# A change to a kernel

A Trainium2 kernel in Tile for eight cores. Each change is traced through the code before it is run; then its result is given, and at the end why.

## The inputs

From the reference program:

~~~python
D_MODEL = 1024
BATCH = 1
SEQ = 512
DEPTH = 1
MEM_LEN = 256
ML_HEADS = 4
ML_DQK = 64
ML_DV = 128
ML_CONV = 4
ML_CHUNK = 64
ML_W = ML_HEADS * ML_DV
ML_QK_W = 2 * ML_HEADS * ML_DQK
RW_HEADS = 8
RW_DH = 64
RW_W = RW_HEADS * RW_DH
RW_DECAY_LORA = 64
RW_AAA_LORA = 64
RW_GATE_LORA = 128
RW_IN_W = 3 * RW_W + RW_DECAY_LORA + RW_AAA_LORA + RW_GATE_LORA
RW_SIZES = (RW_W, RW_W, RW_W, RW_DECAY_LORA, RW_AAA_LORA, RW_GATE_LORA)
RW_GN_EPS = 64e-5
CA_HEADS = 4
CA_DH = 128
CA_W = CA_HEADS * CA_DH
N_BRANCH = 3
IN_SIZES = (ML_QK_W, ML_W, ML_W, ML_HEADS, ML_HEADS, RW_IN_W, CA_W, N_BRANCH * D_MODEL)
D_IN = sum(IN_SIZES)
N_EXPERTS = 32
TOP_K = 4
D_FF = 1024
SWIGLU_LIMIT = 7.0
SWIGLU_ALPHA = 1.702
MOE_BLOCK = 128
DN_ALPHA = (2 * DEPTH) ** 0.25
DN_BETA = (8 * DEPTH) ** -0.25
LN_EPS = 1e-5
kernel_name = 'hybrid_mlstm_rwkv7_xattn_moe_deepnorm'
~~~

The reference program's inputs, by name, type and shape, before any split over the cores:

~~~text
x: bfloat16 [1, 512, 1024]
mem: bfloat16 [1, 256, 1024]
ln_in_g: bfloat16 [1024]
ln_in_b: bfloat16 [1024]
mem_ln_g: bfloat16 [1024]
mem_ln_b: bfloat16 [1024]
w_in: bfloat16 [1, 1024, 6920]
ml_conv_w: bfloat16 [1, 4, 512]
ml_conv_b: bfloat16 [1, 512]
ml_ig_b: bfloat16 [1, 4]
ml_fg_b: bfloat16 [1, 4]
ml_norm_g: bfloat16 [1, 512]
rw_mu: bfloat16 [1, 1792]
rw_w0: bfloat16 [1, 512]
rw_w_up: bfloat16 [1, 64, 512]
rw_a0: bfloat16 [1, 512]
rw_a_up: bfloat16 [1, 64, 512]
rw_g_up: bfloat16 [1, 128, 512]
rw_kk: bfloat16 [1, 512]
rw_ka: bfloat16 [1, 512]
rw_rk: bfloat16 [1, 8, 64]
rw_ln_g: bfloat16 [1, 512]
rw_ln_b: bfloat16 [1, 512]
ca_w_kv: bfloat16 [1, 1024, 1024]
gate_b: bfloat16 [1, 3072]
w_br_ml: bfloat16 [1, 512, 1024]
w_br_rw: bfloat16 [1, 512, 1024]
w_br_ca: bfloat16 [1, 512, 1024]
w_o: bfloat16 [1, 1024, 1024]
ln1_g: bfloat16 [1, 1024]
ln1_b: bfloat16 [1, 1024]
router_w: bfloat16 [1, 1024, 32]
router_b: bfloat16 [1, 32]
w_gu: bfloat16 [1, 32, 1024, 2048]
b_gu: bfloat16 [1, 32, 2048]
w_dn: bfloat16 [1, 32, 1024, 1024]
b_dn: bfloat16 [1, 32, 1024]
ln2_g: bfloat16 [1, 1024]
ln2_b: bfloat16 [1, 1024]
~~~

## The kernel

This version passes the check below. Parts that the changes do not touch are left out, as marked.

~~~python
from contextlib import ExitStack
import numpy as np
import ml_dtypes
import concourse.bass as bass
import concourse.tile as tile
from concourse import mybir
BF = mybir.dt.bfloat16
F32 = mybir.dt.float32
H = mybir.dt.float16
AF = mybir.ActivationFunctionType
OP = mybir.AluOpType
AX = mybir.AxisListType
ALL8 = ("core_a", "core_b", "hbm")
GROUPS = [list(range(8))]
P = 128
ALPHA = 2.0 ** 0.25
CAP = 128
EM05 = float(np.exp(-0.5))
def input_shard_spec():
    s = {}
    for n in ("rw_w0", "rw_a0", "rw_kk", "rw_ka", "rw_ln_g", "rw_ln_b", "ml_norm_g"):
        s[n] = (None, ALL8)
    for n in ("rw_w_up", "rw_a_up", "rw_g_up"):
        s[n] = (None, None, ALL8)
    s["rw_rk"] = (None, ALL8, None)
    for n in ("w_gu", "w_dn"):
        s[n] = (None, ALL8, None, None)
    for n in ("b_gu",):
        s[n] = (None, ALL8, None)
    return s
def bcast(ap, dim, n):
    shape = list(ap.shape)
    shape[dim] = n
    return ap.broadcast_to(shape)
def _consts():
    i = np.arange(128)
    ident = np.eye(128)
# ... lines 38 to 40 left out
    iota = np.tile(i[None, :], (128, 1)).astype(np.float64)
    a = np.arange(64)
    us = np.tile((a[:, None] < a[None, :]).astype(np.float64), (2, 1))
    ui = np.tile((a[:, None] <= a[None, :]).astype(np.float64), (2, 1))
    ls = np.tile((a[:, None] > a[None, :]).astype(np.float64), (2, 1))
    i64 = np.tile(np.eye(64), (2, 1))
# ... lines 47 to 59 left out
def kernel(tc, ins, outs):
    nc = tc.nc
    V, S, G, T, SY = nc.vector, nc.scalar, nc.gpsimd, nc.tensor, nc.sync
# ... lines 63 to 68 left out
    with tc.sbuf_pool(name="cst", bufs=1) as cst, tc.psum_pool(name="ps", bufs=4) as psp, tc.sbuf_pool(name="exp", bufs=3) as expool, ExitStack() as stk2:
        def ps(shape, dt=F32):
            return psp.tile(shape, dt, name="ps", tag="ps")
        def pm(shape, dt=F32):
            return psp.tile(shape, dt, name="pm", tag="pm", bufs=3)
        def pq(shape, dt=F32):
            return psp.tile(shape, dt, name="pq", tag="pq", bufs=1)
        S.preload_act_table_set("natural_log_exp_and_others")
        C = cst.tile([128, arr.shape[1]], BF, name="C")
        def cc(n):
            o, w = off[n]
            return C[:, o:o + w]
        ones = cc("ones")
        kc = cst.tile([P, 3], F32, name="kc")
        for i, c in enumerate((1e-5, 64e-5, -0.5)):
            G.memset(kc[:, i:i + 1], c)
        identH = cst.tile([128, 128], H, name="identH")
        ident = identH[:]
        x1 = cst.tile([P, 512], F32, name="x1")
        XG = cst.tile([P, 4, 1024], H, name="XG")
        GG = cst.tile([P, 4, 32], H, name="GG")
        xs = cst.tile([64, 1056], H, name="xs")
        hsf = cst.tile([P, 128], F32, name="hsf")
        HF = (slice(0, 64), slice(64, 128))
        def load_expert(e, part, pool, after):
            w = pool.tile([P, 8192], BF, name="gr", tag="gr")
            st = 512 if part == 2 else 2048
            G.tensor_copy(out=w[0:1, 0:8192:st], in_=bcast(after, 1, 8192 // st))
            if part < 2:
                v = w[:].rearrange("p (k n) -> p k n", k=4)
                for q in range(2):
                    SY.dma_start(out=v[:, 2 * q:2 * q + 2, :], in_=ins["w_gu"][0, e, 512 * part + 256 * q:512 * part + 256 * q + 256, :].rearrange("(k p) n -> p k n", p=128))
            else:
                v = w[:].rearrange("p (k n) -> p k n", k=8)
                for q in range(2):
                    SY.dma_start(out=v[:, :, 512 * q:512 * q + 512], in_=ins["w_dn"][0, e, :, 512 * q:512 * q + 512].rearrange("(k p) n -> p k n", p=128))
            return v
        def half_rows(pool, name, src, eng=G):
            t = pool.tile([P, 512], BF, name=name)
            for n in range(2):
                eng.dma_start(out=t[HF[n], :], in_=bcast(src[512 * n:512 * n + 512].rearrange("(o n) -> o n", o=1), 0, 64))
            return t
        def half_ln(pool, x, g, b, name, dst=None):
            dst = x if dst is None else dst
            st = pool.tile([P, 6], F32, name=name + "st")
            mv = pool.tile([P, 2], F32, name=name + "mv")
            ms = pool.tile([P, 2], F32, name=name + "ms")
            V.bn_stats(out=st[:], in_=x[:])
            V.bn_aggr(out=mv[:], in_=st[:])
            V.scalar_tensor_tensor(mv[:, 1:2], mv[:, 0:1], mv[:, 0:1], mv[:, 1:2], OP.mult, OP.add)
            p_st = ps([P, 2])
            T.matmul(p_st[:], lhsT=hsf[:], rhs=mv[:], start=True, stop=True)
            V.tensor_copy(out=ms[:], in_=p_st[:])
            V.scalar_tensor_tensor(dst[:], x[:], ms[:, 0:1], g[:], OP.subtract, OP.mult)
            V.scalar_tensor_tensor(ms[:, 1:2], ms[:, 0:1], ms[:, 0:1], ms[:, 1:2], OP.mult, OP.subtract)
            S.activation(ms[:, 1:2], ms[:, 1:2], AF.Ln, bias=kc[:, 0:1], scale=-1.0)
            S.activation(ms[:, 1:2], ms[:, 1:2], AF.Exp, scale=-0.5)
            return ms[:, 1:2]
        with tc.sbuf_pool(name="mix", bufs=1) as mp:
# ... lines 128 to 131 left out
            def wt(n):
                if wcur[1] + 8 * n > 4096:
                    wcur[0] = mp.tile([P, 4096], BF, name="W", tag="w8", bufs=3)
                    wcur[1] = 0
                o = wcur[1]
                wcur[1] += 8 * n
                return wcur[0][:, o:o + 8 * n].rearrange("p (k n) -> p k n", k=8)
            xn = mp.tile([P, 4, 1024], H, name="xn", tag="x8", bufs=2)
            xr = mp.tile([P, 4, 1024], BF, name="xr", tag="x8", bufs=2)
            for t in range(4):
                (SY, S)[t % 2].dma_start(out=xr[:, t, :], in_=ins["x"][0, t * 128:(t + 1) * 128, :])
            prA = mp.tile([16, 128], BF, name="prA")
# ... lines 144 to 146 left out
            V.tensor_copy(out=identH[:], in_=cc("ident"))
            def wload(tile_ap, c0, n, eng=SY, src=win):
                eng.dma_start(out=tile_ap, in_=src[:, bass.ds(c0, n)].rearrange("(k p) n -> p k n", p=128))
            prB = mp.tile([12, 128], BF, name="prB")
# ... lines 151 to 158 left out
            prC = mp.tile([23, 128], BF, name="prC")
# ... lines 160 to 169 left out
            gb = mp.tile([1, 384], BF, name="gb")
# ... lines 171 to 175 left out
            wup = mp.tile([P, 64], BF, name="wup")
            SY.dma_start(out=wup[0:64, :], in_=ins["rw_w_up"][0])
            SY.dma_start(out=wup[64:128, :], in_=ins["rw_a_up"][0])
            wgup = mp.tile([P, 64], BF, name="wgup")
# ... lines 180 to 192 left out
            memr = mp.tile([P, 2, 1024], BF, name="memr", tag="m4", bufs=3)
# ... lines 194 to 196 left out
            wcv = mp.tile([P, 8, 64], BF, name="wcv")[:]
# ... lines 198 to 205 left out
            def params(pr, n, name, ps=ps):
                pf = mp.tile([P, n], F32, name=name)
                pp = ps([P, n], BF)
                T.transpose(pp[:], pr[:], cc("ident")[0:n, 0:n])
                V.tensor_copy(out=pf[:], in_=pp[:])
                return pf
            def power(ap, e, src=None, **kw):
                S.activation(ap, ap if src is None else src, AF.Ln, **kw)
                S.activation(ap, ap, AF.Exp, scale=e)
            def sigmoid(dst, src, tmp, scale=-1.0, post=None, **kw):
                S.activation(tmp, src, AF.Exp, scale=scale, **kw)
                S.activation(tmp, tmp, AF.Ln, bias=1.0)
                S.activation(dst, tmp, AF.Exp, scale=-1.0, **({} if post is None else dict(bias=post)))
            def rows_bcast(name, src, n, dt=BF, parts=64):
                t = mp.tile([parts, n], dt, name=name, tag="t2" if n == 1024 else name, bufs=3 if n == 1024 else 1)
                G.dma_start(out=t[:], in_=bcast(src.rearrange("(o n) -> o n", o=1), 0, parts))
                return t
            def stats(src, np_, nt, name):
                st = mp.tile([np_, nt, 2, 6], F32, name=name + "st")
                mv = mp.tile([np_, nt, 2], F32, name=name + "mv")
                rs = mp.tile([np_, nt], F32, name=name + "rs")
                for t in range(nt):
                    for h in range(2):
                        V.bn_stats(out=st[:, t, h, :], in_=src(t)[:, 512 * h:512 * h + 512])
                    V.bn_aggr(out=mv[:, t, :], in_=st[:, t, :, :])
                power(rs[:], -0.5, src=mv[:, :, 1], bias=kc[0:np_, 0:1])
                return mv, rs
            def norm_T(src, nt, mv, rs, dst, g8, b8, xn, ps=ps):
                for t in range(nt):
                    V.tensor_scalar(xn[:, t, :], src(t), mv[:, t, 0:1], rs[:, t:t + 1], OP.subtract, OP.mult)
                transp(nt, dst, g8, b8, xn, ps)
# ... lines 237 to 249 left out
            xT = mp.tile([P, 8, 513], H, name="xT")
# ... lines 251 to 253 left out
            xstat = mp.tile([P, 4], F32, name="xstat")
# ... lines 255 to 273 left out
            xoT = mp.tile([P, 8, 64], H, name="xoT")
            G.tensor_scalar(xoT[:].rearrange("p k (t c) -> p k t c", t=4), xT[:, :, 1:513].rearrange("p k (t c) -> p k t c", t=4)[:, :, :, bass.ds(pid * 16, 16)], ALPHA, None, OP.mult)
            pf = params(prB, 12, "pfB")
            omm = mp.tile([P, 5], F32, name="omm")
            V.tensor_scalar(omm[:], pf[:, 0:5], -1.0, 1.0, OP.mult, OP.add)
            hb = mp.tile([P, 3], F32, name="hb")
# ... lines 280 to 282 left out
            def proj(w, n, ps=ps):
                p_ = ps([n, 512])
                for k in range(8):
                    lastP[0] = T.matmul(p_[:], lhsT=w[:, k, :], rhs=xc(k), start=(k == 0), stop=(k == 7))
                return p_
            HS = (slice(0, 64), slice(64, 128))
            def fr(name):
                return rp.tile([P, 256], F32, name=name, tag="fr", bufs=11)
            def hr(name, dt=H):
                return rp.tile([P, 256], dt, name=name, tag="hr", bufs=12)
# ... lines 293 to 295 left out
            hml, hca = [mp.tile([64, 8, 64], H, name=n) for n in ("hml", "hca")]
            def shift_full(dst, p_, mcol):
                tmp = rp.tile([P, 512], F32, name="shtmp", tag="fs", bufs=2)
                S.activation(tmp[:], p_[:], AF.Identity, scale=omm[:, mcol:mcol + 1])
                V.scalar_tensor_tensor(dst[:, 1:512], p_[:, 0:511], pf[:, mcol:mcol + 1], tmp[:, 1:512], OP.mult, OP.add)
                V.tensor_copy(out=dst[:, 0:1], in_=tmp[:, 0:1])
            def proj_half(j):
                p_ = ps([P, 257])
                for k in range(8):
                    for h in range(2):
                        T.matmul(p_[HS[h], :], lhsT=wrkv[j][:, k, :], rhs=xT[:, k, 256 * h:256 * h + 257], start=(k == 0), stop=(k == 7))
                tmp = fr("tmp")
                S.activation(tmp[:], p_[:, 1:257], AF.Identity, scale=omm[:, j:j + 1])
                dst = hr("rkv")
                V.scalar_tensor_tensor(dst[:], p_[:, 0:256], pf[:, j:j + 1], tmp[:], OP.mult, OP.add)
                return dst
            wa = rp.tile([P, 512], H, name="wa", tag="wg2", bufs=2)
            gd = rp.tile([P, 512], H, name="gd", tag="wg2", bufs=2)
# ... lines 314 to 326 left out
            th = rp.tile([P, 512], F32, name="th", tag="fs", bufs=2)
            sigmoid(th[0:64], wa[0:64, :], th[0:64], scale=-2.0)
            V.tensor_scalar(wa[0:64, :], th[0:64], 2.0, -1.0, OP.mult, OP.add)
            def up(w, x_, r):
                p_ = ps([P, 256])
                for h in range(2):
                    T.matmul(p_[HS[h], :], lhsT=w[r, :], rhs=x_[r, 256 * h:256 * h + 256], start=True, stop=True)
                return p_
            p_z = up(wup, wa, HS[0])
            p_a = up(wup, wa, HS[1])
# ... lines 337 to 353 left out
            S.activation(Ein[:], cu[:], AF.Exp, scale=-1.0)
            c4 = lambda ap: ap.rearrange("p (j i) -> p j i", j=4)
            Etl = fr("Etl")
            G.tensor_tensor(c4(Etl[:]), bcast(c4(cu[:])[:, :, 63:64], 2, 64), c4(cu[:]), OP.subtract)
# ... lines 358 to 363 left out
            KR = rp.tile([P, 4, 2, 64], BF, name="KR")
# ... lines 365 to 373 left out
            EL = rp.tile([P, 4], F32, name="EL")
            G.tensor_copy(out=EL[:], in_=c4(Ein[:])[:, :, 63])
            DI = fr("DI")
            G.tensor_tensor(c4(DI[:]), bcast(cc("i64").unsqueeze(1), 1, 4), bcast(EL[:].unsqueeze(2), 2, 64), OP.mult)
            CH = [(HS[h], j) for j in range(4) for h in range(2)]
            def ck(j):
                return slice(64 * j, 64 * j + 64)
            def bc(ap, n):
                return bcast(ap.unsqueeze(1), 1, n)
            def m64(name, tag=None, bufs=1):
                return rp.tile([P, 4, 64], H, name=name, tag=tag or name, bufs=bufs)
# ... lines 385 to 389 left out
            AB = rp.tile([P, 4, 2, 64], H, name="AB")
            AK = rp.tile([P, 4, 2, 64], H, name="AK")
# ... lines 392 to 394 left out
            PT = m64("PT", "PT", 2)
# ... lines 396 to 402 left out
            tok = rp.tile([P, 3, 4, 64], H, name="tok")
            RH = rp.tile([P, 4, 2, 64], H, name="RH")
            S.copy(out=tok[:], in_=p_t[:, 1:4])
            S.copy(out=RH[:, :, 0, :], in_=p_t[:, 0])
            B, BT = N1[:], AB[:, :, 0, :]
            for lv in range(5):
# ... lines 409 to 413 left out
                if lv < 4:
# ... lines 415 to 417 left out
                    nBT = m64("nBT", "nBT", 2)
                    S.copy(out=nBT[:], in_=p2[:])
                p3 = ps([P, 4, 64])
                for h, j in CH:
# ... lines 422 to 424 left out
                PT, B = PTn, nB[:]
                if lv < 4:
                    BT = nBT[:]
# ... lines 428 to 430 left out
            for h, j in CH:
                T.matmul(psX[h, j], lhsT=AK[h, j, 0, :], rhs=tok[h, 2, j, :], start=True, stop=True)
            S.copy(out=RH[:, :, 1, :], in_=psX[:])
            psW = ps([P, 4, 2, 64])
            for h, j in CH:
                T.matmul(psW[h, j], lhsT=PT[h, j], rhs=RH[h, j], start=True, stop=True)
            Wn = rp.tile([P, 4, 2, 64], H, name="Wn")
            V.tensor_scalar(Wn[:], psW[:], -1.0, None, OP.mult)
            psM, psQ = ps([P, 4, 2, 64]), ps([P, 4, 2, 64])
            for h, j in CH:
                T.matmul(psM[h, j, 0, :], lhsT=Wn[h, j, 0, :], rhs=tok[h, 0, j, :], start=True, stop=True)
                T.matmul(psM[h, j, 1, :], lhsT=tok[h, 0, j, :], rhs=Wn[h, j, 1, :], start=True, stop=False)
                T.matmul(psM[h, j, 1, :], lhsT=tok[h, 1, j, :], rhs=tok[h, 2, j, :], start=False, stop=True)
            for h, j in CH:
                T.matmul(psQ[h, j, 0, :], lhsT=Wn[h, j, 0, :], rhs=AB[h, j, 1, :], start=True, stop=True)
                T.matmul(psQ[h, j, 1, :], lhsT=Wn[h, j, 1, :], rhs=AB[h, j, 1, :], start=True, stop=False)
                T.matmul(psQ[h, j, 1, :], lhsT=tok[h, 2, j, :], rhs=AK[h, j, 1, :], start=False, stop=True)
            MT, QT, St = m64("MT"), m64("QT"), m64("St")
            Nn, O0 = fr("Nn"), fr("O0")
            V.tensor_tensor(MT[:], psM[:, :, 0, :], c4(DI[:]), OP.add)
            S.copy(out=c4(Nn[:]), in_=psM[:, :, 1, :])
            V.tensor_tensor(QT[:], psQ[:, :, 0, :], KR[:, :, 1, :], OP.add)
            S.copy(out=c4(O0[:]), in_=psQ[:, :, 1, :])
            G.memset(St[0:64, 0, :], 0.0)
            psO = ps([P, 4, 64])
            for j in range(8):
                h, i = HS[j // 4], j % 4
                if j < 7:
                    nx = St[HS[(j + 1) // 4], (j + 1) % 4, :]
                    if j == 0:
                        V.tensor_copy(out=nx, in_=psM[h, i, 1, :])
                    else:
                        pS = ps([P, 64])
                        T.matmul(pS[h, :], lhsT=MT[h, i, :], rhs=St[h, i, :], start=True, stop=True)
                        V.tensor_tensor(nx, pS[h, :], c4(Nn[:])[h, i, :], OP.add)
                T.matmul(psO[h, i, :], lhsT=St[h, i, :], rhs=QT[h, i, :], start=True, stop=True)
            gdt = rp.tile([P, 512], F32, name="gdt", tag="fs", bufs=2)
            sigmoid(gd[:], gd[:], gdt[:])
            p_g = up(wgup, gd, slice(0, 128))
            rkr = rp.tile([P, P], H, name="rkr")
# ... lines 471 to 479 left out
            def headnorm(o_f, red, w, n, eps, alloc, nm, ps=ps, pool=None):
                ob = (pool or rp).tile([P, w], H, name=nm + "ob")
                S.copy(out=ob[:], in_=o_f)
                pm = ps([P, w])
                T.matmul(pm[:], lhsT=red, rhs=ob[:], start=True, stop=True)
                od = alloc(nm + "od")
                V.scalar_tensor_tensor(od[:], pm[:], -1.0 / n, o_f, OP.mult, OP.add)
                S.activation(ob[:], od[:], AF.Square)
                pv = ps([P, w])
# ... lines 489 to 491 left out
                V.tensor_tensor(od[:], od[:], rr[:], OP.mult)
                return od
            o_ = fr("o_")
            V.tensor_tensor(c4(o_[:]), psO[:], c4(O0[:]), OP.add)
            hrs = mp.tile([64, 8, 64], H, name="hrs")
# ... lines 497 to 501 left out
            stk.close()
            expr = stk2.enter_context(tc.sbuf_pool(name="expr", bufs=2, side="right", reuse_waits="tile"))
            def a2a(dst, src, pat, sizes, stream):
                with tc.collective(replica_groups=GROUPS, shared_outs=[dst], sems=1, stream=stream) as cx:
                    inc = cx.remote_dma_broadcast_einops(dst, src, remote_sem=cx.sems[0], rearrange=pat, sizes=sizes)
                    cx.wait_inc(cx.sems[0], inc, acquire=[dst])
            memT = mp.tile([P, 8, 256], H, name="memT", tag="m4", bufs=3)
            mvm, rsm = stats(lambda t: memr[:, t, :], P, 2, "m")
            memn = mp.tile([P, 2, 1024], H, name="memn", tag="m4", bufs=3)
            norm_T(lambda t: memr[:, t, :], 2, mvm, rsm, lambda k: memT[:, k, :], pc[:, 7:15], pc[:, 15:23], memn[:], pq)
            p_K = pq([P, 256])
            for k in range(8):
                T.matmul(p_K[:], lhsT=wck[:, k, :], rhs=memT[:, k, :], start=(k == 0), stop=(k == 7))
            KT = mp.tile([P, 256], H, name="KT")
            S.copy(out=KT[:], in_=p_K[:])
            p_V = pq([P, 2, 64])
            for m in range(2):
                for k in range(8):
                    T.matmul(p_V[:, m, :], lhsT=memT[:, k, 128 * m:128 * m + 128], rhs=wcv[:, k, :], start=(k == 0), stop=(k == 7))
            Vc = mp.tile([P, 2, 64], H, name="Vc")
            S.copy(out=Vc[:], in_=p_V[:])
            p_q = proj(wcq, 128, pq)
            qc = mp.tile([P, 512], H, name="qc")
            S.activation(qc[:], p_q[:], AF.Copy, scale=float(128 ** -0.5))
            pr = mp.tile([P, 4, 256], H, name="pr", tag="t2", bufs=3)
            mx = mp.tile([P, 4], F32, name="mx")
            sm = mp.tile([P, 4], F32, name="sm")
# ... lines 529 to 540 left out
            for m in range(2):
                for t in range(4):
                    T.transpose(p_pt[:, m, t, :], pr[:, t, 128 * m:128 * m + 128], ident)
            prT = mp.tile([P, 2, 512], H, name="prT", tag="t2", bufs=3)
            V.tensor_copy(out=prT[:].rearrange("p m (t c) -> p m t c", t=4), in_=p_pt[:])
            p_h = pq([64, 512])
            for m in range(2):
                T.matmul(p_h[:], lhsT=Vc[:, m, :], rhs=prT[:, m, :], start=(m == 0), stop=(m == 1))
            S.copy(out=hca[:].rearrange("p s (t q) -> p s t q", t=4), in_=perm(p_h[:]))
            p_qk = proj(wqk, 128, pm)
            ub = mp.tile([P, 515], H, name="ub")
            G.memset(ub[:, 0:3], 0.0)
            S.copy(out=ub[:, 3:515], in_=p_qk[:])
            cd = mp.tile([P, 4, 128], H, name="cd", tag="b5", bufs=4)
            for j in range(4):
                G.tensor_scalar(cd[:, j, :], ident, pc[:, j:j + 1], None, OP.mult)
            cbn = mp.tile([P, 1], F32, name="cbn")
            G.tensor_scalar(cbn[:], pc[:, 4:5], -1.0, None, OP.mult)
            p_z3 = pm([P, 512])
            for j in range(4):
                T.matmul(p_z3[:], lhsT=cd[:, j, :], rhs=ub[:, j:j + 512], start=(j == 0), stop=(j == 3))
            sg = mp.tile([P, 512], F32, name="sg", tag="f5", bufs=5)
            sigmoid(sg[:], p_z3[:], sg[:], bias=cbn[:])
            qT = mp.tile([64, 512], H, name="qT", tag="b5", bufs=4)
            kT = mp.tile([64, 512], H, name="kT", tag="b5", bufs=4)
            V.scalar_tensor_tensor(qT[:], p_z3[0:64], pc[0:64, 4:5], sg[0:64], OP.add, OP.mult)
            V.scalar_tensor_tensor(kT[:], p_z3[64:128], pc[64:128, 4:5], sg[64:128], OP.add, OP.mult)
            pvv = pm([P, 4, 128])
            for t in range(4):
                for k in range(8):
                    T.matmul(pvv[:, t, :], lhsT=xT[:, k, 1 + 128 * t:129 + 128 * t], rhs=wmv[:, k, :], start=(k == 0), stop=(k == 7))
            vm = mp.tile([P, 4, 128], H, name="vm", tag="b5", bufs=4)
            S.copy(out=vm[:], in_=pvv[:])
            p_og = proj(wog, 97, pm)
            og = mp.tile([64, 512], F32, name="og", tag="f5", bufs=5)
            sigmoid(og[:], p_og[0:64], og[:])
            G.tensor_scalar(og[:], og[:], pc[0:64, 5:6], None, OP.mult)
            rows = mp.tile([1, 4, 512], F32, name="rows", tag="x8", bufs=2)
# ... lines 579 to 586 left out
            onef = mp.tile([1, 512], F32, name="onef", tag="f5", bufs=5)
# ... lines 588 to 592 left out
            V.tensor_scalar(Mr, Mr, -1.0, None, OP.mult)
            p_M = pm([P, 512])
            T.matmul(p_M[:], lhsT=onef[:, 0:128], rhs=Mr, start=True, stop=True)
            Mb = mp.tile([P, 512], F32, name="Mb", tag="f5", bufs=5)
            S.copy(out=Mb[:], in_=p_M[:])
            p_F = pm([P, 512])
            T.matmul(p_F[:], lhsT=onef[:, 0:128], rhs=t0, start=True, stop=True)
            p_gc = pm([P, 4])
            for i in range(4):
                T.matmul(p_gc[:, i:i + 1], lhsT=gr[:, 128 * i:128 * i + 128], rhs=onef[:, 0:1], start=True, stop=True)
            gc = mp.tile([P, 4], F32, name="gc")
            V.tensor_copy(out=gc[:], in_=p_gc[:])
            flo = mp.tile([P, 512], F32, name="flo", tag="f5", bufs=5)
            S.activation(flo[:], p_F[:], AF.Exp)
            p_num, p_den = pm([P, 512]), pm([P, 512])
            for i in range(4):
                w = 512 - 128 * i
                E = mp.tile([P, 512], F32, name="E", tag="f5", bufs=5)
                G.tensor_tensor(E[:, 0:128], Mb[:, 128 * i:128 * i + 128], cc("negmask"), OP.add)
                S.activation(E[:, 0:128], E[:, 0:128], AF.Exp, bias=gc[:, i:i + 1])
                if i < 3:
                    S.activation(E[:, 128:w], Mb[:, 128 * i + 128:512], AF.Exp, bias=gc[:, i:i + 1])
                p_s = pm([P, 512])
                T.matmul(p_s[:, 0:w], lhsT=kT[:, 128 * i:128 * i + 128], rhs=qT[:, 128 * i:512], start=True, stop=True)
                PTm = mp.tile([P, 512], H, name="PTm", tag="PTm", bufs=2)
# ... lines 618 to 620 left out
            dn = mp.tile([P, 512], F32, name="dn", tag="f5", bufs=5)
# ... lines 622 to 625 left out
            od2 = headnorm(dn[:], ones, 512, 128, kc[:, 0:1], lambda nm: mp.tile([P, 512], F32, name=nm, tag="f5", bufs=5), "ml", pm, mp)
            V.tensor_tensor(hml[:].rearrange("p s (t q) -> p s t q", t=4), perm(od2[0:64]), perm(og[:]), OP.mult)
            gs = mp.tile([P, 4, 384], H, name="gs", tag="gs", bufs=1)
            for t in range(4):
                p_u = pq([P, 384])
                for k in range(8):
                    T.matmul(p_u[:], lhsT=xT[:, k, 1 + 128 * t:129 + 128 * t], rhs=wg[:, k, :], start=(k == 0), stop=False)
                T.matmul(p_u[:], lhsT=ones[0:1, :], rhs=gb[:], start=False, stop=True)
                gst = mp.tile([P, 512], F32, name="gst", tag="gst", bufs=1)
                sigmoid(gs[:, t, :], p_u[:], gst[:, 0:384])
            gt = XG[0:64].rearrange("p t f -> p (t f)")[:, 0:3072].rearrange("p (r f) -> p r f", r=8)
            HRW, HML, HCA = [mp.tile([P, 4, 64], H, name=n) for n in ("HRW", "HML", "HCA")]
            a2a(gt, gs[:], "R (S p) t f -> S (t p) R f", None, "Gx")
            for dst, src, st in ((HRW, hrs, "B"), (HML, hml, "A"), (HCA, hca, "A2")):
                a2a(dst[:], src[:], "R (p q) S f -> S (R p) q f", dict(q=4), st)
            gt2 = mp.tile([P, 4, 384], H, name="gt2", tag="gs", bufs=1)
            for n in range(2):
                G.tensor_copy(out=gt2[HF[n]], in_=gt[:, 4 * n:4 * n + 4, :])
            EX1 = []
            wbr = []
            for b, n in enumerate(("w_br_rw", "w_br_ca", "w_br_ml")):
                if b == 2:
                    EX1.append(load_expert(1, 0, expr, hrs[0:1, 0, 0:1]))
                wb = mp.tile([P, 4, 1024], BF, name="W", tag="w8", bufs=3)
                SY.dma_start(out=wb[:], in_=ins[n][0].rearrange("(k q) n -> k q n", q=4))
                wbr.append(wb)
            wo = []
            for i in range(2):
                woi = mp.tile([P, 4, 1024], BF, name="wo", tag="x8", bufs=2)
                SY.dma_start(out=woi[:], in_=ins["w_o"][0, 512 * i:512 * i + 512, :].rearrange("(k p) n -> p k n", p=128))
                wo.append(woi)
            EX1.append(load_expert(1, 1, expr, HML[0:1, 0, 0:1]))
            def f32h(name):
                return mp.tile([P, 512], F32, name=name, tag="f5", bufs=5)
            def branch(b, src, gidx, pool, dt=F32):
                p_y = pool([P, 512])
                for q in range(4):
                    for n in range(2):
                        T.matmul(p_y[HF[n], :], lhsT=src[:, q, :], rhs=wbr[b][:, q, 512 * n:512 * n + 512], start=(q == 0), stop=(q == 3))
                y = f32h("y") if dt == F32 else mp.tile([P, 512], dt, name="yl")
                V.tensor_tensor(y[:].rearrange("p (r c) -> p r c", r=4), p_y[:].rearrange("p (r c) -> p r c", r=4), gt2[:, :, 128 * gidx:128 * gidx + 128], OP.mult)
                return y
            y0 = branch(0, HRW, 1, ps)
            y1 = branch(1, HCA, 2, ps)
            yb = mp.tile([P, 512], H, name="yb")
            V.tensor_tensor(yb[:], y0[:], y1[:], OP.add)
            yl = branch(2, HML, 0, ps, H)
            p_yT = ps([P, 4, 128])
            for i, y in enumerate((yb, yl)):
                for c in range(4):
                    T.matmul(p_yT[:, c, :], lhsT=y[:, 128 * c:128 * c + 128], rhs=ident, start=(i == 0 and c == 0), stop=(i == 1), skip_group_check=True)
            yT = mp.tile([P, 4, 128], H, name="yT")
            V.tensor_copy(out=yT[:], in_=p_yT[:])
            g1r = half_rows(mp, "g1r", ins["ln1_g"][0])
            b1r = half_rows(mp, "b1r", ins["ln1_b"][0])
            p_z2 = ps([P, 512])
            for k in range(8):
                for n in range(2):
                    T.matmul(p_z2[HF[n], :], lhsT=yT[:, k % 4, HF[k // 4]], rhs=wo[k // 4][:, k % 4, 512 * n:512 * n + 512], start=(k == 0), stop=(k == 7), skip_group_check=True)
                    if k == 0:
                        for c in range(4):
                            T.matmul(p_z2[HF[n], 128 * c:128 * c + 128], lhsT=xoT[:, 4 * n + c, :], rhs=ident, start=False, stop=False, skip_group_check=True)
            rs1 = half_ln(mp, p_z2, g1r, b1r, "l1", x1)
            V.scalar_tensor_tensor(x1[:], x1[:], rs1, b1r[:], OP.mult, OP.add)
            S.copy(out=xs[:, 0:512], in_=x1[HF[0], :])
            V.tensor_copy(out=xs[:, 512:1024], in_=x1[HF[1], :])
            with tc.collective(replica_groups=GROUPS, shared_outs=[XG[:]], sems=1, stream="C") as cx:
                inc = cx.remote_dma_broadcast_einops(XG[:], xs[:, 0:1024], remote_sem=cx.sems[0], repeat="R (t p) f -> S (R p) t f", sizes=dict(t=4))
                cx.wait_inc(cx.sems[0], inc, acquire=[XG[:]])
            rwb = mp.tile([P, 8, 32], BF, name="rwb")
            G.dma_start(out=rwb[:], in_=ins["router_w"][0].rearrange("(k p) e -> p k e", p=128))
            rwf = mp.tile([P, 8, 32], F32, name="rwf")
            G.tensor_copy(out=rwf[:], in_=rwb[:])
            rbr = rows_bcast("rbr", ins["router_b"][0], 32)
            idf = mp.tile([P, 128], F32, name="idf")
            G.tensor_copy(out=idf[:], in_=ident)
            p_xT = ps([P, 4, 128])
            for c in range(4):
                T.transpose(p_xT[:, c, :], x1[:, 128 * c:128 * c + 128], idf[:])
            x1T = mp.tile([P, 4, 128], F32, name="x1T", tag="t2", bufs=3)
            V.tensor_copy(out=x1T[:], in_=p_xT[:])
            p_l = ps([64, 32])
            for k in range(8):
                T.matmul(p_l[:], lhsT=x1T[:, k % 4, HF[k // 4]], rhs=rwf[:, k, :], start=(k == 0), stop=(k == 7))
            lg = mp.tile([64, 32], F32, name="lg")
            V.tensor_tensor(lg[:], p_l[:], rbr[:], OP.add)
            t8 = mp.tile([64, 8], F32, name="t8")
            V.max(out=t8[:], in_=lg[:])
            ng = mp.tile([64, 2], F32, name="ng")
            V.tensor_scalar(ng[:, 0:1], t8[:, 0:1], -1.0, None, OP.mult)
            ee = mp.tile([64, 32], F32, name="ee")
            S.activation(ee[:], lg[:], AF.Exp, bias=ng[:, 0:1])
            V.scalar_tensor_tensor(ee[:], lg[:], t8[:, 3:4], ee[:], OP.is_ge, OP.mult, accum_out=ng[:, 1:2])
            V.reciprocal(ng[:, 1:2], ng[:, 1:2])
            V.tensor_scalar(xs[:, 1024:1056], ee[:], ng[:, 1:2], None, OP.mult)
            with tc.collective(replica_groups=GROUPS, shared_outs=[GG[:]], sems=1, stream="C2") as cx:
                inc = cx.remote_dma_broadcast_einops(GG[:], xs[:, 1024:1056], remote_sem=cx.sems[0], repeat="R (t p) f -> S (R p) t f", sizes=dict(t=4))
                cx.wait_inc(cx.sems[0], inc, acquire=[GG[:]])
        with tc.sbuf_pool(name="exp2", bufs=3, reuse_waits="tile") as expool2, tc.sbuf_pool(name="moe", bufs=1, reuse_waits="tile") as mo:
            ga = GG[0:1, 0, 0:1]
            ew = [E0, [EX1[0], EX1[1], load_expert(1, 2, expool2, ga)],
                  [load_expert(2, 0, expool2, ga), load_expert(2, 1, expool2, ga), load_expert(2, 2, expool, ga)],
                  [load_expert(3, 0, expool, ga), load_expert(3, 1, expool, ga), load_expert(3, 2, expr, ga)]]
            g2r = half_rows(mo, "g2r", ins["ln2_g"][0], SY)
            b2r = half_rows(mo, "b2r", ins["ln2_b"][0], SY)
            bgr = mo.tile([32, 256], BF, name="bgr")
            SY.dma_start(out=bgr[:], in_=ins["b_gu"][0].rearrange("e (f c) -> (e f) c", f=8))
            bdn = mo.tile([32, 1024], BF, name="bdn")
            SY.dma_start(out=bdn[:], in_=ins["b_dn"][0])
            hbuf = [[mo.tile([P, 4, 128], H, name="%s%d" % (n, i)) for i in range(2)] for n in ("gl", "li")]
            ybuf = [mo.tile([P, 8, 128], H, name="yT%d" % i) for i in range(2)]
            for t in ybuf:
                V.memset(t[:], 0.0)
            for row in hbuf:
                for t in row:
                    V.memset(t[:], 0.0)
            p_g8 = pm([32, 64], H)
            T.transpose(p_g8[:], xs[:, 1024:1056], ident[0:64, 0:64])
            g8 = mo.tile([32, 64], H, name="g8")
            V.tensor_copy(out=g8[:], in_=p_g8[:])
            p_b2 = pm([P, 512])
            for n in range(2):
                T.matmul(p_b2[HF[n], :], lhsT=g8[:], rhs=bdn[:, 512 * n:512 * n + 512], start=True, stop=True)
            V.scalar_tensor_tensor(x1[:], x1[:], ALPHA, p_b2[:], OP.mult, OP.add)
            bgu = mo.tile([P, 2, 32], F32, name="bgu")
            for o in range(2):
                p_bg = pm([P, 32], BF)
                T.transpose(p_bg[:], bgr[:, o:256:2], cc("ident")[0:32, 0:32])
                V.tensor_copy(out=bgu[:, o, :], in_=p_bg[:])
            gl = mo.tile([P, 4, 4], F32, name="gl")
            V.tensor_copy(out=gl[:], in_=GG[:, :, bass.ds(pid * 4, 4)])
            mk = mo.tile([P, 4, 4], H, name="mk")
# ... lines 758 to 761 left out
            for i in range(4):
                for j in range(i):
                    T.matmul(p_r[:, i, :], lhsT=ones, rhs=mk[:, j, :], start=(j == 0), stop=False)
                T.matmul(p_r[:, i, :], lhsT=cc("tri"), rhs=mk[:, i, :], start=(i == 0), stop=True)
            cf = mo.tile([1, 5], F32, name="cf")
            ci = mo.tile([1, 5], mybir.dt.int32, name="ci")
            V.tensor_scalar(cf[:, 0:4], p_r[0:1, 4, :], float(CAP), 1.0, OP.min, OP.max)
            V.tensor_reduce(cf[:, 4:5], p_r[0:1, 4, :], AX.X, OP.max)
            V.tensor_copy(out=ci[:], in_=cf[:])
            rk2 = mo.tile([P, 4, 4], F32, name="rk2")
            V.scalar_tensor_tensor(rk2[:], p_r[:, 0:4, :], 1e4, mk[:], OP.add, OP.mult)
            V.tensor_scalar(rk2[:], rk2[:], -1e4, None, OP.add)
            ET = mybir.EngineType
            _, counts = nc.values_load_multi_w_load_instructions(ci[0:1, 0:4], engines=(ET.PE, ET.DVE), min_val=1, max_val=CAP)
            cmax = nc.values_load(ci[0:1, 4:5], min_val=0, max_val=512)
            rT = [T.shape_register(e) for e in range(4)]
# ... lines 778 to 785 left out
            Pm = mo.tile([P, 4, 4, 128], BF, name="Pm")
            XeT = mo.tile([P, 4, 8, 128], BF, name="XeT")
            PGT = mo.tile([P, 4, 4, 128], BF, name="PGT")
            cs = mo.tile([P, 4, 1024], H, name="cs")
            def onehot(e):
                for t in range(4):
                    V.tensor_scalar(Pm[:, t, e, :], cc("iota"), rk2[:, t, e:e + 1], None, OP.is_equal)
            def dispatch(e, dyn):
                mv = (lambda ap: ap.shape_from_register(rT[e])) if dyn else (lambda ap: ap)
                cv = (lambda ap: ap.shape_from_register(rV[4 + e])) if dyn else (lambda ap: ap)
                for kk in range(2):
                    p_d = (ps, pm)[kk]([P, 4, 128])
                    for k in range(4):
                        c = 128 * (4 * kk + k)
                        for t in range(4):
                            T.matmul(mv(p_d[:, k, 0:CAP]), lhsT=XG[:, t, c:c + 128], rhs=mv(Pm[:, t, e, 0:CAP]), start=(t == 0), stop=(t == 3))
                    V.tensor_copy(out=cv(XeT[:, e, 4 * kk:4 * kk + 4, 0:CAP]), in_=cv(p_d[:, :, 0:CAP]))
            def gather_gates(e):
                PG = mo.tile([P, 4, 128], H, name="PG", tag="PG", bufs=2)
                for t in range(4):
                    G.tensor_scalar(PG[:, t, :], Pm[:, t, e, :], gl[:, t, e:e + 1], None, OP.mult)
                p_pg = ps([P, 4, 128], H)
                for t in range(4):
                    T.transpose(p_pg[:, t, :], PG[:, t, :], ident)
                S.copy(out=PGT[:, e], in_=p_pg[:])
            def gate_up(e, glo, ghi, dyn):
                mv = (lambda ap: ap.shape_from_register(rT[e])) if dyn else (lambda ap: ap)
                vv = (lambda ap: ap.shape_from_register(rV[e])) if dyn else (lambda ap: ap)
                hT = mo.tile([P, 8, 128], BF, name="hT", tag="hT", bufs=2)
                for f4 in range(2):
                    t1, t2 = hbuf[0][f4], hbuf[1][f4]
                    for o, pf_, dst in ((0, ps, t1), (1, pm, t2)):
                        pp = pf_([P, 4, 128])
                        for f in range(4):
                            fb = 4 * f4 + f
                            for k in range(8):
                                T.matmul(mv(pp[:, f, 0:CAP]), lhsT=(glo, ghi)[k // 4][:, k % 4, 256 * fb + o:256 * fb + 256:2], rhs=mv(XeT[:, e, k, 0:CAP]), start=(k == 0), stop=(k == 7))
                        for f in range(4):
                            b = bgu[:, o, 8 * e + 4 * f4 + f:8 * e + 4 * f4 + f + 1]
                            V.tensor_scalar(vv(dst[:, f, 0:CAP]), vv(pp[:, f, 0:CAP]), b, 7.0, OP.add, OP.min)
                    sgm = mo.tile([P, 4, 128], H, name="sgm", tag="sgm", bufs=2)
                    hw = mo.tile([P, 4, 128], H, name="hw", tag="hw", bufs=2)
                    S.activation(sgm[:], t1[:], AF.Sigmoid, scale=1.702)
                    V.tensor_scalar(hw[:], t2[:], -7.0, 1.0, OP.max, OP.add)
                    V.tensor_tensor(hw[:], hw[:], t1[:], OP.mult)
                    V.tensor_tensor(hT[:, 4 * f4:4 * f4 + 4, :], hw[:], sgm[:], OP.mult)
                return hT
            def down(e, hT, dn_, dyn):
                mv = (lambda ap: ap.shape_from_register(rT[e])) if dyn else (lambda ap: ap)
                cv = (lambda ap: ap.shape_from_register(rV[4 + e])) if dyn else (lambda ap: ap)
                yT = ybuf[e % 2]
                ye = mo.tile([P, 1024], H, name="ye%d" % e)
                for n in range(2):
                    p_y = (ps, pm)[n]([P, 4, 128])
                    for c in range(4):
                        for fb in range(8):
                            T.matmul(mv(p_y[:, c, 0:CAP]), lhsT=dn_[:, fb, 512 * n + 128 * c:512 * n + 128 * c + 128], rhs=mv(hT[:, fb, 0:CAP]), start=(fb == 0), stop=(fb == 7))
                    V.tensor_copy(out=cv(yT[:, 4 * n:4 * n + 4, 0:CAP]), in_=cv(p_y[:, :, 0:CAP]))
                for n in range(2):
                    p_y = (ps, pm)[n]([P, 4, 128], H)
                    for c in range(4):
                        T.transpose(p_y[:, c, :], yT[:, 4 * n + c, :], ident)
                    if n:
                        V.tensor_copy(out=ye[:, 512:1024], in_=p_y[:].rearrange("p c m -> p (c m)"))
                    else:
                        S.copy(out=ye[:, 0:512], in_=p_y[:].rearrange("p c m -> p (c m)"))
                return ye
            def combine(yes, evac, carry=()):
                for n in range(2):
                    for t in range(4):
                        p_c = (ps, pm)[t % 2]([P, 512])
                        more = t in carry
                        for i, (e, ye) in enumerate(yes):
                            T.matmul(p_c[:], lhsT=PGT[:, e, t, :], rhs=ye[:, 512 * n:512 * n + 512], start=(i == 0), stop=(i == len(yes) - 1 and not more))
                        if more:
                            T.matmul(p_c[:], lhsT=ident, rhs=cs[:, t, 512 * n:512 * n + 512], start=False, stop=True)
                        evac(t, n, p_c)
            for e in range(4):
                onehot(e)
                dispatch(e, True)
            def put(t, n, p_c):
                dst = cs[:, t, 512 * n:512 * n + 512]
                if t % 2:
                    S.copy(out=dst, in_=p_c[:])
                else:
                    V.tensor_copy(out=dst, in_=p_c[:])
            def add(t, n, p_c):
                dst = cs[:, t, 512 * n:512 * n + 512]
                V.tensor_tensor(dst, p_c[:], dst, OP.add)
            yes = []
            for e in range(3):
                hT = gate_up(e, ew[e][0], ew[e][1], True)
                yes.append((e, down(e, hT, ew[e][2], True)))
                gather_gates(e)
            hT = gate_up(3, ew[3][0], ew[3][1], True)
            gather_gates(3)
            combine(yes, put)
            yes = [(3, down(3, hT, ew[3][2], True))]
            combine(yes, lambda t, n, p_c: (put if t % 2 else add)(t, n, p_c), (1, 3))
            after.close()
            with tc.If(cmax > CAP):
                with tc.For_i(0, (512 + CAP - 1) // CAP - 1, 1):
                    V.tensor_scalar(rk2[:], rk2[:], -float(CAP), None, OP.add)
                    yo = []
                    for e in range(4):
                        onehot(e)
                        dispatch(e, False)
                        gather_gates(e)
                        w = [load_expert(e, i, expool, XG[0:1, 0, 0:1]) for i in range(3)]
                        yo.append((e, down(e, gate_up(e, w[0], w[1], False), w[2], False)))
                    combine(yo, add)
            rct = expool.tile([P, 8192], H, name="gr", tag="gr")
            rc = rct[0:64, :].rearrange("p (r f) -> p r f", r=8)
            with tc.collective(replica_groups=GROUPS, shared_outs=[rc], sems=1, stream="D") as cx:
                inc = cx.remote_dma_broadcast_einops(rc, cs[:], remote_sem=cx.sems[0], rearrange="R (S p) t f -> S (t p) R f")
                cx.wait_inc(cx.sems[0], inc, acquire=[rc])
            tc.keep_in_program_order(S.preload_act_table_set("natural_log_exp_and_others"))
            x2 = mo.tile([P, 512], F32, name="x2")
            p_o = ps([P, 512])
            for r in range(8):
                for n in range(2):
                    T.matmul(p_o[HF[n], :], lhsT=ident[0:64, 0:64], rhs=rc[:, r, 512 * n:512 * n + 512], start=(r == 0), stop=(r == 7))
            V.tensor_tensor(x2[:], x1[:], p_o[:], OP.add)
            rs2 = half_ln(mo, x2, g2r, b2r, "l2")
            xo2 = mo.tile([P, 512], BF, name="xo2")
            V.scalar_tensor_tensor(xo2[:], x2[:], rs2, b2r[:], OP.mult, OP.add)
            fit = expool.tile([P, 8192], BF, name="gr", tag="gr")
            fin = fit[:, 0:4096].rearrange("p (t f) -> p t f", t=4)
            with tc.collective(replica_groups=GROUPS, shared_outs=[fin], sems=2, stream="E") as cx:
                incs = [cx.remote_dma_broadcast_einops(fin[:, :, 512 * n:512 * n + 512], xo2[HF[n], :], remote_sem=cx.sems[n], repeat="R (t p) f -> S (R p) t f", sizes=dict(t=4)) for n in range(2)]
                for n in range(2):
                    cx.wait_inc(cx.sems[n], incs[n], acquire=[fin[:, :, 512 * n:512 * n + 512]])
            for n in range(2):
                (SY, S)[n].dma_start(out=out[0][:, 512 * n:512 * n + 512].rearrange("(t p) d -> p t d", p=128), in_=fin[:, :, 512 * n:512 * n + 512])
~~~

## The check

Each version is built for the chip and then run in the instruction-level simulator with its race detector on. The run must end, and the outputs must be finite and agree with the reference within bounds. A version can fail by a data race, a semaphore race, a deadlock, NaN or inf, wrong values, a read of memory that it has not written, or a refusal by the build. The simulator fills memory that was never written with NaN and refuses most reads of bytes that still belong to an earlier tile. Tile gives a tile its slot at its first write; tiles of one tag take their slots in the order in which the code first writes them, while other ready work may be reordered; a deadlock over slots is found when the kernel is built.

## Change 1, to the kernel above

~~~diff
--- before.py
+++ after.py
@@ -723,7 +723,7 @@
                 cx.wait_inc(cx.sems[0], inc, acquire=[GG[:]])
         with tc.sbuf_pool(name="exp2", bufs=3, reuse_waits="tile") as expool2, tc.sbuf_pool(name="moe", bufs=1, reuse_waits="tile") as mo:
             ga = GG[0:1, 0, 0:1]
-            ew = [E0, [EX1[0], EX1[1], load_expert(1, 2, expool2, ga)],
+            ew = [E0, [EX1[0], EX1[1], load_expert(1, 2, expool2, HML[0:1, 0, 0:1])],
                   [load_expert(2, 0, expool2, ga), load_expert(2, 1, expool2, ga), load_expert(2, 2, expool, ga)],
                   [load_expert(3, 0, expool, ga), load_expert(3, 1, expool, ga), load_expert(3, 2, expr, ga)]]
             g2r = half_rows(mo, "g2r", ins["ln2_g"][0], SY)
~~~

### Trace

1. The diff has one hunk. In the second entry of `ew`, the last argument of `load_expert(1, 2, expool2, ...)` changes from `ga`, which is `GG[0:1, 0, 0:1]`, to `HML[0:1, 0, 0:1]`. It touches the source of one GpSimd copy, the first `gr` tile of pool `exp2`, and the lifetime of `HML`. No shape, PSUM bank or named semaphore changes.

2. Operand legality. Inside `load_expert`, `part == 2` gives `st = 512`, so `G.tensor_copy(out=w[0:1, 0:8192:st], in_=bcast(after, 1, 8192 // st))` writes 16 elements at columns 0, 512, ..., 7680 of partition 0. `HML` is `mp.tile([P, 4, 64], H)`, so the slice is `[1, 1]` in fp16, the same shape and dtype as `ga`. Both operands are in SBUF on partition 0, and GpSimd may read and write SBUF. This closes as legal.

3. Are the marker values replaced before use? The two DMAs write `v[:, :, 0:512]` and `v[:, :, 512:1024]` for all eight `k`, which is all 8192 columns on 128 partitions. Marker columns 0, 512, 1024 and on to 7680 are all covered. The DMAs follow the copy as a write after a write that Tile tracks, so the value of `HML[0,0,0]` cannot reach the result.

4. Was `HML` written? Its collective is the second trip of `for dst, src, st in (...)`, stream "A", ending in `cx.wait_inc(..., acquire=[dst])`. `EX1.append(load_expert(1, 1, expr, HML[0:1, 0, 0:1]))` and `branch(2, HML, 0, ps, H)` read it afterwards. The bytes were defined while `mix` was open, so an unwritten read is not the concern.

5. Is `HML` still a live tile at the new read? It is created by `HRW, HML, HCA = [mp.tile([P, 4, 64], H, name=n) ...]`, in the pool opened by `with tc.sbuf_pool(name="mix", bufs=1) as mp`. The last line of that block is the `GG` collective. `with tc.sbuf_pool(name="exp2", ...)` stands at the indentation of `mix`, after it has ended. The new read is therefore outside the scope of its owner. `GG`, the old operand, comes from `cst`, which encloses both blocks. The other markers traced here, `hrs` and the earlier `HML`, are used inside `mix`; the overflow loop uses `XG`, again from `cst`.

6. What does the late read do to slot order? Tile issues a release per tile that depends on all of its accessors. The copy is now an accessor of `HML`, so the release of `HML` must follow the copy. The copy is also the first write of `w`, which is when `w` asks for its slot, and that slot is in `exp2`, opened on space given back by `mix`. If that allocation needs the release of `HML`, the edges are: copy waits for the slot, slot waits for `mix` space, that space waits for the release of `HML`, and that release waits for the copy. With `ga` the last edge is absent.

7. Does `reuse_waits="tile"` break the circle? It narrows waits to individual tiles, so a slot whose bytes never held `HML` could escape. One `gr` tile is 8192 × 2 = 16384 bytes per partition and `exp2` has three, 49152 in all. `HML` takes 4 × 64 × 2 = 512 bytes. In `mix`, `w8` takes 3 × 8192 and `x8` 2 × 8192, so `HML`, created late, may lie beyond the first slot. Lines 128 to 131 and other allocations are left out, and the exact overlap is not decidable. The escape remains possible.

8. Other orders. `load_expert(2, ...)` and `load_expert(3, ...)` still use `ga`. Starting this load earlier lets it meet unfinished readers of old `mix` bytes, such as `wbr` matmuls, but those are tracked accessors and the new tile waits for them. `HML` itself has fully arrived, so no peer still writes it. No separate data race follows.

9. Weighing: arithmetic and operands are sound; the fault is a marker read from a tile whose pool has closed, by the very instruction that claims space in the successor pool. The likeliest first failure is a slot cycle found when the kernel is built. A plain refusal of the closed pool's tile, or a pass if the slot does not depend on `HML`, are the alternatives.

Verdict before the run: it deadlocks (chance of passing: 24 in 100).

### Result

The version deadlocked.

~~~text
concourse.bass_interp.DeadlockException: Deadlock detected!
Tile gr_1386 (needed by I-1387, InstTensorCopy from kernel.py::96) is waiting for a slot of tag 'gr' (without tag= or offset=, a tile's tag is its name) of pool 'exp' (bufs=3); all of that tag's slots are held by gr_191, gr_195, gr_199.
Tile gr_1398 (needed by I-1399, InstTensorCopy from kernel.py::96) is waiting for a slot of tag 'gr' (without tag= or offset=, a tile's tag is its name) of pool 'expr' (bufs=2); all of that tag's slots are held by gr_1215, gr_1225.
If the tiles on a line above must be live at the same time, raise bufs= for their tag or give some of them another tag.
Core 0, ins I-1367, BassTilePoolBoundary (release boundary of pool mix) from kernel.py::127 deadlocked waiting for instruction I-1375, InstTensorCopy from kernel.py::96 to complete in instruction I-1367
Core 0, ins I-1367, BassTilePoolBoundary (release boundary of pool mix) from kernel.py::127 deadlocked waiting for instruction I-4385, BassTileRelease from test.py::544 to start in instruction I-1367
Core 0, ins I-1368, BassTilePoolBoundary (alloc boundary of pool exp2) from kernel.py::724 deadlocked waiting for instruction I-1367, BassTilePoolBoundary (release boundary of pool mix) from kernel.py::127 to start in instruction I-1368
Core 0, ins I-1371, BassTilePoolBoundary (alloc boundary of pool moe) from kernel.py::724 deadlocked waiting for instruction I-1367, BassTilePoolBoundary (release boundary of pool mix) from kernel.py::127 to start in instruction I-1371
Core 0, ins I-1375, InstTensorCopy from kernel.py::96 deadlocked waiting for instruction I-1368, BassTilePoolBoundary (alloc boundary of pool exp2) from kernel.py::724 to complete in instruction I-1375
Core 0, ins I-1376, InstDMACopy from kernel.py::104 deadlocked waiting for instruction I-1375, InstTensorCopy from kernel.py::96 to complete in instruction I-1376
[cut]
~~~

## Trying a fix

Step 6 found it: copy I-1375 waits for exp2's boundary I-1368, that for mix's I-1367, and I-1367 for I-1375. Release I-4385 is likely HML's. Reading EX1[1], held in expr and itself loaded behind HML, keeps the gate without touching mix.

~~~diff
--- before.py
+++ after.py
@@ -724,5 +724,5 @@
         with tc.sbuf_pool(name="exp2", bufs=3, reuse_waits="tile") as expool2, tc.sbuf_pool(name="moe", bufs=1, reuse_waits="tile") as mo:
             ga = GG[0:1, 0, 0:1]
-            ew = [E0, [EX1[0], EX1[1], load_expert(1, 2, expool2, HML[0:1, 0, 0:1])],
+            ew = [E0, [EX1[0], EX1[1], load_expert(1, 2, expool2, EX1[1][0:1, 0, 0:1])],
                   [load_expert(2, 0, expool2, ga), load_expert(2, 1, expool2, ga), load_expert(2, 2, expool, ga)],
                   [load_expert(3, 0, expool, ga), load_expert(3, 1, expool, ga), load_expert(3, 2, expr, ga)]]
~~~

The marker now comes from a live expr tile, so mix can close before exp2 opens. The slice is one bfloat16 element, written by the first w_gu load, and no space is added. The new read must end before load_expert(3, 2, expr, ga) can reuse that slot if it gets EX1[1]'s; it stands earlier in the code. Old mix bytes remain guarded by tracked accesses, so a hidden second fault seems unlikely. Chance of passing: 90 in 100.

The patched version passed the check.

The run confirms that a gate tile living in `expr` removes the ring; the patched version was not run on a chip. It does not show when the load starts. The patch cures the fault and leaves `HML` as an indirect gate, but adds a wait for the first `w_gu` load into `EX1[1]`. Copying the marker inside `mix` into a small `cst` tile is another place to mend, untested.

## Why change 1 failed

The rule comes from the message: the release boundary of `mix` stands behind every reader of its tiles, and the alloc boundary of `exp2` stands behind that release. A first write into `exp2` may therefore not read a tile of `mix`, and `reuse_waits="tile"` did not dissolve these boundaries. Before the change, `ga` protected the line: it is a slice of `GG` from `cst`, which outlives both pools.

On a chip. The build stops while the instructions are being ordered, so no program exists and nothing reaches a chip.

The trace in hindsight. The forecast was right. Steps 5 and 6 decided it, and both hold on the point that matters.

Step 7 is false: "a slot whose bytes never held `HML` could escape" and "The escape remains possible." The printed edges run through pool boundaries and name no overlap of the slot with the bytes of `HML`. Step 7 also rested on left-out allocations.

Step 8 is false in "Starting this load earlier": in the failing version the marker copy cannot start at all, so neither can the load behind it.

Step 9 is loose in "a slot cycle": the ring runs through the boundaries of `mix` and `exp2`, and neither slot line names `exp2`.

The result settles the doubt in step 6 about whether the allocation depends on the release. It also rules out step 9's alternatives of a pass or a plain refusal.

To carry over. When an instruction that writes a tile gets a new input operand, check which pool owns the tile it reads: if that pool's block has closed and the written tile is in a pool allocated behind that release, the release waits for the read and the read for the release.
